# Overlapping the start-up normalisation and the layer-1 depthwise convolution across chunks on the Vector and Scalar engines

A Trainium2 kernel in raw Bass, reviewed for correctness before it was run.

## The reference

~~~python
import jax, jax.numpy as jnp
from jax import lax
import numpy as np
D_MODEL = 1024
BATCH = 1
SEQ = 512
DEPTH = 2
DEC_BATCH = 8
DEC_SEQ = 4
PAST_LEN = 2048
PAGE_SIZE = 128
HEAD_DIM = 64
D_A = D_MODEL // 2
D_B = D_MODEL // 2
N_HEADS_B = D_B // HEAD_DIM
CONV_A = 3
D_C = D_MODEL
CONV_C = 31
D_FF = ((8 * D_MODEL // 3 + 127) // 128) * 128
CONV_FFN = 3
Q_BLOCK = 128
N_EVEN = (DEPTH + 1) // 2
N_ODD = DEPTH // 2
EPS = 1e-6
D_IN0 = 3 * D_A + 3 * D_B + N_HEADS_B
kernel_name = 'hybrid_shortconv_fox_conformer_convffn_step'
def rmsnorm(x, g):
    xf = x.astype(jnp.float32)
    y = xf * lax.rsqrt(jnp.mean(xf * xf, axis=-1, keepdims=True) + EPS)
    return (y * g.astype(jnp.float32)).astype(x.dtype)
def layernorm(x, g, b):
    xf = x.astype(jnp.float32)
    mu = jnp.mean(xf, axis=-1, keepdims=True)
    xc = xf - mu
    y = xc * lax.rsqrt(jnp.mean(xc * xc, axis=-1, keepdims=True) + EPS)
    return (y * g.astype(jnp.float32) + b.astype(jnp.float32)).astype(x.dtype)
def causal_dwconv(u, hist, w):
    ext = jnp.concatenate([hist.astype(u.dtype), u], axis=1)
    y = lax.conv_general_dilated(ext, w[:, None, :].astype(u.dtype), window_strides=(1,),
                                 padding='VALID', dimension_numbers=('NWC', 'WIO', 'NWC'),
                                 feature_group_count=u.shape[-1])
    return y, ext[:, ext.shape[1] - (w.shape[0] - 1):]
def ab_inputs(x, hist, norm_g, w_in, b_f, conv_w, q_g, k_g):
    bsz, t = x.shape[0], x.shape[1]
    h = rmsnorm(x, norm_g) @ w_in
    splits = [D_A, 2 * D_A, 3 * D_A, 3 * D_A + D_B, 3 * D_A + 2 * D_B, 3 * D_A + 3 * D_B]
    gb, gc, hv, q, k, v, fl = jnp.split(h, splits, axis=-1)
    yc, new_hist = causal_dwconv(gc * hv, hist, conv_w)
    y_a = gb * yc
    q = rmsnorm(q.reshape(bsz, t, N_HEADS_B, HEAD_DIM), q_g)
    k = rmsnorm(k.reshape(bsz, t, N_HEADS_B, HEAD_DIM), k_g)
    v = v.reshape(bsz, t, N_HEADS_B, HEAD_DIM)
    logf = jax.nn.log_sigmoid((fl + b_f).astype(jnp.float32))
    return y_a, q, k, v, logf, new_hist
def fox_attend(q, k, v, cq, ck, q_pos, k_pos):
    s = jnp.einsum('bqhd,bkhd->bhqk', q, k, preferred_element_type=jnp.float32) * (HEAD_DIM ** -0.5)
    s = s + (jnp.transpose(cq, (0, 2, 1))[:, :, :, None] - jnp.transpose(ck, (0, 2, 1))[:, :, None, :])
    s = jnp.where(k_pos[None, :] <= q_pos[:, None], s, -jnp.inf)
    p = jax.nn.softmax(s, axis=-1)
    return jnp.einsum('bhqk,bkhd->bqhd', p.astype(v.dtype), v)
def fox_prompt(q, k, v, logf):
    bsz, s_len, h, d = q.shape
    c = jnp.cumsum(logf, axis=1)
    nb = s_len // Q_BLOCK
    qb = q.reshape(bsz, nb, Q_BLOCK, h, d).transpose(1, 0, 2, 3, 4)
    cb = c.reshape(bsz, nb, Q_BLOCK, h).transpose(1, 0, 2, 3)
    k_pos = jnp.arange(s_len)
    def block(args):
        qi, ci, i = args
        q_pos = i * Q_BLOCK + jnp.arange(Q_BLOCK)
        return fox_attend(qi, k, v, ci, c, q_pos, k_pos)
    out = lax.map(block, (qb, cb, jnp.arange(nb)))
    return out.transpose(1, 0, 2, 3, 4).reshape(bsz, s_len, h * d)
def fox_sample(q, k_new, v_new, logf_new, k_pool, v_pool, logf_pool, page_table):
    bsz, t, h, d = q.shape
    p_len = page_table.shape[1] * PAGE_SIZE
    k_all = jnp.concatenate([k_pool[page_table].reshape(bsz, p_len, h, d).astype(k_new.dtype), k_new], axis=1)
    v_all = jnp.concatenate([v_pool[page_table].reshape(bsz, p_len, h, d).astype(v_new.dtype), v_new], axis=1)
    lf_all = jnp.concatenate([logf_pool[page_table].reshape(bsz, p_len, h).astype(jnp.float32), logf_new], axis=1)
    c = jnp.cumsum(lf_all, axis=1)
    q_pos = p_len + jnp.arange(t)
    k_pos = jnp.arange(p_len + t)
    out = fox_attend(q, k_all, v_all, c[:, p_len:], c, q_pos, k_pos)
    return out.reshape(bsz, t, h * d)
def conformer_conv(x, hist, norm_g, w_pw1, b_pw1, conv_w, conv_b, ln_g, ln_b, w_pw2):
    a, g = jnp.split(rmsnorm(x, norm_g) @ w_pw1 + b_pw1, 2, axis=-1)
    u = a * jax.nn.sigmoid(g)
    y, new_hist = causal_dwconv(u, hist, conv_w)
    y = layernorm(y + conv_b, ln_g, ln_b)
    return jax.nn.silu(y) @ w_pw2, new_hist
def conv_ffn(x, hist, norm_g, w_up, conv_w, w_down):
    gate, val = jnp.split(rmsnorm(x, norm_g) @ w_up, 2, axis=-1)
    gconv, new_hist = causal_dwconv(gate, hist, conv_w)
    return (jax.nn.silu(gconv) * val) @ w_down, new_hist
def setup_inputs(seed: int = 0) -> dict:
    key = jax.random.key(seed)
    ks = jax.random.split(key, 32)
    n_pages = PAST_LEN // PAGE_SIZE
    n_used = DEC_BATCH * n_pages
    n_pool = n_used + n_used // 4
    def nrm(k, shape, scale):
        return jax.random.normal(k, shape, jnp.float32) * scale
    return {
        'x_prompt': nrm(ks[0], (BATCH, SEQ, D_MODEL), 1.0),
        'x_sample': nrm(ks[1], (DEC_BATCH, DEC_SEQ, D_MODEL), 1.0),
        'cache_k': nrm(ks[2], (N_EVEN, n_pool, PAGE_SIZE, N_HEADS_B, HEAD_DIM), 1.0),
        'cache_v': nrm(ks[3], (N_EVEN, n_pool, PAGE_SIZE, N_HEADS_B, HEAD_DIM), 1.0),
        'cache_logf': jax.nn.log_sigmoid(3.0 + nrm(ks[4], (N_EVEN, n_pool, PAGE_SIZE, N_HEADS_B), 1.0)),
        'page_table': jax.random.permutation(ks[5], n_pool)[:n_used].reshape(DEC_BATCH, n_pages).astype(jnp.int32),
        'state_conv_a': nrm(ks[6], (N_EVEN, DEC_BATCH, CONV_A - 1, D_A), 1.0),
        'state_conv_c': nrm(ks[7], (N_ODD, DEC_BATCH, CONV_C - 1, D_C), 1.0),
        'state_ffn': nrm(ks[8], (DEPTH, DEC_BATCH, CONV_FFN - 1, D_FF), 1.0),
        'norm_mix0': 1.0 + nrm(ks[9], (N_EVEN, D_MODEL), 0.02),
        'w_in0': nrm(ks[10], (N_EVEN, D_MODEL, D_IN0), D_MODEL ** -0.5),
        'b_forget': 3.0 + nrm(ks[11], (N_EVEN, N_HEADS_B), 0.1),
        'conv_a_w': nrm(ks[12], (N_EVEN, CONV_A, D_A), CONV_A ** -0.5),
        'q_norm': 1.0 + nrm(ks[13], (N_EVEN, HEAD_DIM), 0.02),
        'k_norm': 1.0 + nrm(ks[14], (N_EVEN, HEAD_DIM), 0.02),
        'w_out0': nrm(ks[15], (N_EVEN, D_A + D_B, D_MODEL), (D_A + D_B) ** -0.5),
        'norm_mix1': 1.0 + nrm(ks[16], (N_ODD, D_MODEL), 0.02),
        'w_pw1': nrm(ks[17], (N_ODD, D_MODEL, 2 * D_C), D_MODEL ** -0.5),
        'b_pw1': nrm(ks[18], (N_ODD, 2 * D_C), 0.02),
        'conv_c_w': nrm(ks[19], (N_ODD, CONV_C, D_C), CONV_C ** -0.5),
        'conv_c_b': nrm(ks[20], (N_ODD, D_C), 0.02),
        'ln_c_g': 1.0 + nrm(ks[21], (N_ODD, D_C), 0.02),
        'ln_c_b': nrm(ks[22], (N_ODD, D_C), 0.02),
        'w_pw2': nrm(ks[23], (N_ODD, D_C, D_MODEL), D_C ** -0.5),
        'norm_ffn': 1.0 + nrm(ks[24], (DEPTH, D_MODEL), 0.02),
        'w_up': nrm(ks[25], (DEPTH, D_MODEL, 2 * D_FF), D_MODEL ** -0.5),
        'conv_ffn_w': nrm(ks[26], (DEPTH, CONV_FFN, D_FF), CONV_FFN ** -0.5),
        'w_down': nrm(ks[27], (DEPTH, D_FF, D_MODEL), D_FF ** -0.5),
    }
def reference(x_prompt, x_sample, cache_k, cache_v, cache_logf, page_table, state_conv_a,
              state_conv_c, state_ffn, norm_mix0, w_in0, b_forget, conv_a_w, q_norm, k_norm,
              w_out0, norm_mix1, w_pw1, b_pw1, conv_c_w, conv_c_b, ln_c_g, ln_c_b, w_pw2,
              norm_ffn, w_up, conv_ffn_w, w_down):
    yp, ys = x_prompt, x_sample
    pca, sca, pk, sk, pv, sv, plf, slf, pcc, scc, pff, sff = ([] for _ in range(12))
    for layer in range(DEPTH):
        i = layer // 2
        if layer % 2 == 0:
            zero_a = jnp.zeros((yp.shape[0], CONV_A - 1, D_A), yp.dtype)
            ya, q, k, v, lf, ha = ab_inputs(yp, zero_a, norm_mix0[i], w_in0[i], b_forget[i],
                                            conv_a_w[i], q_norm[i], k_norm[i])
            yb = fox_prompt(q, k, v, lf)
            yp = yp + jnp.concatenate([ya, yb.astype(ya.dtype)], axis=-1) @ w_out0[i]
            pca.append(ha); pk.append(k); pv.append(v); plf.append(lf)
            ya, q, k, v, lf, ha = ab_inputs(ys, state_conv_a[i], norm_mix0[i], w_in0[i], b_forget[i],
                                            conv_a_w[i], q_norm[i], k_norm[i])
            yb = fox_sample(q, k, v, lf, cache_k[i], cache_v[i], cache_logf[i], page_table)
            ys = ys + jnp.concatenate([ya, yb.astype(ya.dtype)], axis=-1) @ w_out0[i]
            sca.append(ha); sk.append(k); sv.append(v); slf.append(lf)
        else:
            zero_c = jnp.zeros((yp.shape[0], CONV_C - 1, D_C), yp.dtype)
            mp, hc = conformer_conv(yp, zero_c, norm_mix1[i], w_pw1[i], b_pw1[i], conv_c_w[i],
                                    conv_c_b[i], ln_c_g[i], ln_c_b[i], w_pw2[i])
            yp = yp + mp
            pcc.append(hc)
            ms, hc = conformer_conv(ys, state_conv_c[i], norm_mix1[i], w_pw1[i], b_pw1[i], conv_c_w[i],
                                    conv_c_b[i], ln_c_g[i], ln_c_b[i], w_pw2[i])
            ys = ys + ms
            scc.append(hc)
        zero_f = jnp.zeros((yp.shape[0], CONV_FFN - 1, D_FF), yp.dtype)
        fp, hf = conv_ffn(yp, zero_f, norm_ffn[layer], w_up[layer], conv_ffn_w[layer], w_down[layer])
        yp = yp + fp
        pff.append(hf)
        fs, hf = conv_ffn(ys, state_ffn[layer], norm_ffn[layer], w_up[layer], conv_ffn_w[layer], w_down[layer])
        ys = ys + fs
        sff.append(hf)
    return (yp, ys,
            jnp.stack(pca), jnp.stack(sca),
            jnp.stack(pk), jnp.stack(sk),
            jnp.stack(pv), jnp.stack(sv),
            jnp.stack(plf), jnp.stack(slf),
            jnp.stack(pcc), jnp.stack(scc),
            jnp.stack(pff), jnp.stack(sff))
_drawn_inputs = setup_inputs
def setup_inputs(seed=0):
    import zlib
    import numpy as np
    out = dict(_drawn_inputs(seed))
    spreads = {}
    factors = {'q_norm': 8.0,
     'k_norm': 2.933,
     'b_pw1': 2.722,
     'conv_c_b': 3.29,
     'ln_c_g': 5.359,
     'ln_c_b': 6.418}
    for name, (base, spread) in spreads.items():
        noise = np.random.default_rng([zlib.crc32(name.encode()), seed]).standard_normal(out[name].shape)
        drawn = base * np.exp(spread * noise) if base else spread * noise
        out[name] = __import__('jax').numpy.asarray(drawn.astype(out[name].dtype))
    for name, factor in factors.items():
        out[name] = (out[name] * factor).astype(out[name].dtype)
    return out
~~~

## The kernel before

This version passed the check below.

Parts that the change does not touch are left out, as marked.

~~~python
from contextlib import ExitStack, contextmanager
import concourse.bass as bass
from concourse import mybir
F32 = mybir.dt.float32
F32R = mybir.dt.float32r
I32 = mybir.dt.int32
ALU = mybir.AluOpType
ACT = mybir.ActivationFunctionType
AX = mybir.AxisListType
ds = bass.ds
P = 128
D = 1024
DC = D // P
TP = 512
NB, NT = 8, 4
TS = NB * NT
T = TP + TS
HT = T // 2
NH, HD = 8, 64
PG = 16
NPOOL = 160
DFF = 2816
FC = DFF // P
HALF = (12, 10)
CA, CF, CC = 3, 3, 31
PE_SHIFTS = list(range(0, 24, 2))
DVE_SHIFTS = [n for n in range(1, CC, 2)] + list(range(24, CC, 2))
PT = len(PE_SHIFTS)
CW = PE_SHIFTS[-1] + 1
EPS = 1e-6
MASKED = -1e30
SLOTS = 4
KS, VS = 8, 8
SCRATCH = 1024
NQ = T - TP
UT = (CC - 1) + TS
FT = 2 + 2 * NB
# ... lines 38 to 95 left out
def build(nc, a, o):
# ... lines 97 to 99 left out
    with ExitStack() as ctx:
        sem = lambda name: ctx.enter_context(nc.semaphore(name))
# ... lines 102 to 111 left out
        CH = T * 4
# ... lines 113 to 219 left out
        pair = [nc.alloc_psum_tensor(f"pair{n}", [P, 2, 512], F32) for n in range(2)]
        psum_s = nc.alloc_psum_tensor("psum_s", [P, 2, 512], F32)
        bank = [nc.alloc_psum_tensor(f"bank{n}", [P, 512], F32) for n in range(2)]
# ... lines 223 to 270 left out
        R = {}
# ... lines 272 to 275 left out
        XN = dict(init=0, **{p.name: p.group0 for p in order if p.residual})
        NORM = dict(init=0, out=1, down01=2, pw2=3)
        SUM = dict(init=0, out=1, down01=2, mean=3, var=4, pw2=5)
        SQ = dict(init=0, out=1, down01=2, var=3, pw2=4)
        GAIN = dict(init=("mix0", 0), out=("ffn", 0), down01=("mix1", 0), pw2=("ffn", DC))
        HB = dict(out=0, up0=8, pw2=8 + FC, up1=16 + FC)
# ... lines 282 to 303 left out
        def _(sp):
# ... lines 305 to 420 left out
            n_out.append(n_out[0])
            sp.wait_ge(s_slab, ph["down01"].slab1)
            for k in range(2):
                sp.dma_start(c_row[:, k, :], a["state_conv_c"][0, 4 * k:4 * k + 4].rearrange("b t d -> (b t) d"))\
# ... lines 425 to 428 left out
            for i in range(2):
                for j in range(4):
                    load(ph["pw2"], i, j, cols(a["w_pw2"][0], i * 512 + j * P))
            sp.wait_ge(s_rowsd, R["conv_c"] + 2)
            out(o["p_conv_c"][0, 0], u_row[0:CC - 1, :])
            for b in range(NB):
# ... lines 435 to 447 left out
        def _(pool):
# ... lines 449 to 477 left out
            g.tensor_tensor(fw_l[:, :, :], fw[:, :, :], fw_h[:, :, :].bitcast(F32), ALU.subtract).then_inc(s_fw, 1)
            def split_low(turn, slot, tiles):
                n = tiles * P
                pool.wait_ge(s_hi, turn * 4 + (slot + 1))
                g.tensor_tensor(w_l[:, slot, 0:n], w_raw[:, slot, 0:n], w_h[:, slot, 0:n].bitcast(F32),
                                ALU.subtract).then_inc(s_lo, 1)
            for slot in range(3):
                split_low(0, slot, DC)
            for phase in (ph["qkv"], ph["gates"]):
# ... lines 487 to 489 left out
                turns(pool, phase, turn)
            pool.wait_ge(s_slab, ph["gates"].slab1)
            g.memset(blocks[:, :], 1.0).then_inc(s_blk, 1)
            for k, (step, base, row) in enumerate(((-NT, 0, 1), (NT, NT - 1, -1))):
# ... lines 494 to 507 left out
            def ffn(l):
                for half in range(2):
                    pu, pd = ph[f"up{l}{half}"], ph[f"down{l}{half}"]
                    def turn(i, last):
                        for j in range(4):
                            ahead(split_low, pu, i, j, last)
                            if j % 2:
                                k = i * 2 + (l * FC + half * HALF[0] + j // 2)
                                pool.wait_ge(s_sl, k + 1)
                                pool.wait_ge(s_r, SQ["out" if l == 0 else "pw2"] + 1)
                                pool.wait_ge(s_free, pu.group(i, j) - 3)
                                g.tensor_tensor(sr[:, j // 2, :], sl[:, j // 2, :], r_all[:, :], ALU.mult)\
                                 .then_inc(s_sr, 1)
# ... lines 521 to 530 left out
                        if phase is ph["pw1"] and j % 2:
                            pool.wait_ge(s_uh, i * 2 + (j // 2 + 1))
                            g.tensor_tensor(u_l[:, j // 2, 0:TP], u[:, j // 2, 0:TP], u_h[:, j // 2, 0:TP].bitcast(F32),
                                            ALU.subtract).then_inc(s_ul, 1)
                turns(pool, phase, turn)
            ffn(1)
        @block.scalar
        def _(act):
            A = nc.scalar.activation
            def apart(i):
                if not isinstance(i, int):
                    act.wait_ge(s_cst, 15)
            def split_high(turn, slot, tiles):
                n = tiles * P
                act.wait_ge(s_raw[slot], turn * 16 + 16)
                if not (isinstance(turn, int) and turn == 0):
                    act.wait_ge(s_slab, turn * 4 + (slot - 3))
                A(w_h[:, slot, 0:n], w_raw[:, slot, 0:n], ACT.Copy).then_inc(s_hi, 1)
            def norm_work(stage, m, b):
                name, g0 = GAIN[stage]
                act.wait_ge(s_xnew, m + (XN[stage] + 1))
                if not (isinstance(m, int) and m < 2):
                    act.wait_ge(s_ss, m + 9 * SUM[stage])
                apart(m)
                A(sq[:, b, :], x[:, ds(m, 1), :].rearrange("p a t -> p (a t)"), ACT.Square).then_inc(s_sq, 1)
                A(xa_h[:, ds(m, 1), :].rearrange("p a t -> p (a t)"), x[:, ds(m, 1), :].rearrange("p a t -> p (a t)"),
                  ACT.Copy, scale=par(name, m + g0)).then_inc(s_xhi, 1)
            def root(k):
                act.wait_ge(s_var, k + 1)
                A(r_all[:, :], r_all[:, :], ACT.Sqrt).then_inc(s_rt, 1)
            act.wait_ge(s_miscd, 1)
            for m in range(DC):
                norm_work("init", m, m % 2)
            for slot in range(3):
                split_high(0, slot, DC)
            act.wait_ge(s_fw, 32)
            A(fw_h[:, :, :], fw[:, :, :], ACT.Copy).then_inc(s_fw, 1)
            root(0)
            for i in range(3):
                for j in range(4):
                    ahead(split_high, ph["qkv"], i, j, i == 2)
            act.wait_ge(s_fz, 1)
            A(fe[:, :], fz[:, :], ACT.Abs).then_inc(s_fe, 1)
            act.wait_ge(s_fe, 1)
            A(fe[:, :], fe[:, :], ACT.Exp, scale=-1.0).then_inc(s_fe, 1)
            act.wait_ge(s_fe, 2)
            A(fe[:, :], fe[:, :], ACT.Ln, bias=1.0).then_inc(s_fe, 1)
            for i in range(3):
                for j in range(4):
                    ahead(split_high, ph["gates"], i, j, i == 2)
                    c = 4 * i + j
                    if c < 8:
                        act.wait_ge(s_free, c + 1)
                        if c >= 2:
                            act.wait_ge(s_misc, 6 + c - 2)
                        A(sq[:, c % 2, :], qkv[:, c, :], ACT.Square).then_inc(s_qsq, 1)
                        act.wait_ge(s_hv, c + 1)
                        A(tmp[:, c % 2, :], tmp[:, c % 2, :], ACT.Sqrt).then_inc(s_hrt, 1)
                    else:
                        m = c - 8
                        act.wait_ge(s_ya, m + 1)
                        A(h_h[:, m, :], g4[:, m, :], ACT.Copy).then_inc(s_hhi, 1)
            for h in range(NH):
                act.wait_ge(s_cbp, h + 1)
                A(cb[:, h, :], bank[(h + 1) % 2][:, :], ACT.Copy).then_inc(s_cb, 1)
            for t in range(5):
                for kv in range(2):
                    n = P if t < 4 else TS
# ... lines 599 to 610 left out
            one = lambda ap: ap.rearrange("p a t -> p (a t)")
            def batch_exps(b, par):
                act.wait_ge(s_sm, b + 1)
                A(pr[:, :, :], sc[:, :, :], ACT.Exp).then_inc(s_p, 1)
                act.wait_ge(s_p, b + 1)
                A(pr_h[:, par, :, :], pr[:, :, :], ACT.Copy).then_inc(s_ph, 1)
            def batch_q(b, bb):
                for dst, src in ((qs_h, q_diag[:, :, :, :]), (qs_l, qd_l[:, :, :, :].bitcast(F32))):
# ... lines 619 to 706 left out
            def ffn(l):
                root(SQ["out" if l == 0 else "pw2"])
                for half in range(2):
                    pu, pd = ph[f"up{l}{half}"], ph[f"down{l}{half}"]
                    def turn(i, last):
                        for j in range(4):
# ... lines 713 to 720 left out
                            else:
                                act.wait_ge(s_free, pu.group(i, j) + 1)
                                apart(i)
                                A(h_h[:, ds(i * 2 + b, 1), :].rearrange("p a t -> p (a t)"), tmp[:, b, :],
# ... lines 725 to 735 left out
            def diagonals(c, b):
                if not (isinstance(c, int) and c < 2):
                    act.wait_ge(s_cvp, c - 1)
                apart(c)
                for n, shift in enumerate(PE_SHIFTS):
# ... lines 741 to 743 left out
            def turn(i, last):
                for j in range(4):
# ... lines 746 to 748 left out
                    if j % 2:
                        c, b = i * 2 + j // 2, j // 2
                        act.wait_ge(s_free, ph["pw1"].group(i, j) + 1)
                        apart(i)
                        A(sg[:, b, :], sg[:, b, :], ACT.Sigmoid, bias=par("b_pw1", c + DC)).then_inc(s_sig, 1)
                        act.wait_ge(s_u, c + 1)
                        A(u_h[:, b, 0:TP], u[:, b, 0:TP], ACT.Copy).then_inc(s_uh, 1)
            turns(act, ph["pw1"], turn, peel=1)
            for q in range(2):
                rows_of(512, UT, R["conv_c"] + q, u_row[:, q * 512:q * 512 + 512])
            for m in range(DC):
                act.wait_ge(s_xc, m + 1)
                if m >= 2:
                    act.wait_ge(s_ss, 9 * SUM["var"] + m)
                A(sq[:, m % 2, :], yc[:, m, :], ACT.Square).then_inc(s_sq, 1)
            root(SQ["var"])
            for m in range(DC):
                act.wait_ge(s_ty, m + 1)
                if m >= 2:
                    act.wait_ge(s_hlo, HB["pw2"] + m - 1)
                A(tmp[:, m % 2, :], yc[:, m, :], ACT.Silu, scale=par("ln_g", m), bias=par("ln_b", m)).then_inc(s_s32, 1)
                act.wait_ge(s_s32, m + 1)
                A(h_h[:, m, :], tmp[:, m % 2, :], ACT.Copy).then_inc(s_hhi, 1)
            residual(ph["pw2"], "pw2")
            ffn(1)
# ... lines 774 to 781 left out
        def _(dve):
            V = nc.vector
            st = Steps()
            flat = lambda ap: ap.rearrange("p a t -> p (a t)")
            def after():
                dve.wait_ge(s_dve, st.now())
            dve.wait_ge(s_misc, 1)
            V.tensor_copy(params[:, :], bank[0][:, 0:n_rows]).then_inc(s_miscd, 1)
            dve.wait_ge(s_miscd, 1)
            def clear_sum(n):
                if n:
                    dve.wait_ge(s_stat, n)
                V.memset(ssum[:, :], 0.0).then_inc(s_ss, 1)
            def norm_work(stage, m, b):
                name, g0 = GAIN[stage]
                dve.wait_ge(s_sq, m + (8 * SQ[stage] + 1))
                dve.wait_ge(s_ss, m + (9 * SUM[stage] + 1))
                V.tensor_tensor(ssum[:, :], ssum[:, :], sq[:, b, :], ALU.add).then_inc(s_ss, 1)
                dve.wait_ge(s_xhi, m + (8 * NORM[stage] + 1))
                V.scalar_tensor_tensor(flat(xa_l[:, ds(m, 1), :]), flat(x[:, ds(m, 1), :]), par(name, m + g0),
                                       flat(xa_h[:, ds(m, 1), :]).bitcast(F32), ALU.mult, ALU.subtract)\
                 .then_inc(s_xlo, 1)
            def inv_rms(k, n):
                dve.wait_ge(s_stat, n + 1)
                V.tensor_scalar(halves(r_all[:, :]), psum_s[:, :, 0:HT], 1.0 / D, EPS, ALU.mult, ALU.add)\
                 .then_inc(s_var, 1)
                dve.wait_ge(s_rt, k + 1)
                V.reciprocal(r_all[:, :], r_all[:, :]).then_inc(s_r, 1)
                dve.wait_ge(s_r, k + 1)
            def scaled(dst, s, b):
                dve.wait_ge(s_slab, s + 1)
                V.tensor_tensor(halves(dst), gview(b), halves(r_all[:, :]), ALU.mult).then_inc(s_free, 1)
            clear_sum(0)
            for m in range(DC):
                dve.wait_ge(s_tp, m + 1)
                V.tensor_copy(x[:, m, 0:TP], pair[m % 2][:, 0, :]).then_inc(s_dve, 1)
                st.tick()
                V.tensor_copy(x[:, m, TP:T], pair[m % 2][:, 1, 0:TS]).then_inc(s_xnew, 1)
                dve.wait_ge(s_xnew, m + 1)
                after()
                norm_work("init", m, m % 2)
            dve.wait_ge(s_misc, 2)
            V.tensor_copy(ext_a[:, :, :, 0:CA - 1],
                          bank[1][:, 0:8 * NB].rearrange("p (c b t) -> p c b t", c=4, b=NB)).then_inc(s_miscd, 1)
            inv_rms(0, 0)
            for g in range(4):
                scaled(qkv[:, g, :], g, g % 2)
            dve.wait_ge(s_misc, 3)
            V.tensor_copy(lf_k[:, :, :].rearrange("p (s h) g -> p s (h g)", s=2), psum_s[:, :, :]).then_inc(s_miscd, 1)
            V.memset(suf[:, :, PG - 1:PG], 0.0).then_inc(s_dve, 1)
            st.tick()
            dve.wait_ge(s_miscd, 3)
            for p in range(PG - 2, -1, -1):
                after()
                V.tensor_tensor(suf[:, :, p:p + 1], suf[:, :, p + 1:p + 2], lf_k[:, :, p + 1:p + 2], ALU.add)\
                 .then_inc(s_dve if p else s_suf, 1)
                if p:
                    st.tick()
            for g in range(4, 8):
                scaled(qkv[:, g, :], g, g % 2)
            dve.wait_ge(s_misc, 4)
            for half in range(2):
                V.tensor_copy(dk[:, :, :, 4 * half:4 * half + 4].rearrange("p b g h -> p h (b g)"),
                              psum_s[:, half, :].rearrange("p (h g) -> p h g", h=4)).then_inc(s_miscd, 1)
            V.memset(seg[:, :], 1.0).then_inc(s_dve, 1)
            st.tick()
            after()
            V.memset(seg[:, TP:T].rearrange("p (b t) -> p b t", t=NT)[:, :, 0:1], 0.0).then_inc(s_dve, 1)
            st.tick()
            for g in range(8, 12):
                scaled(qkv[:, g, :], g, g % 2)
            dve.wait_ge(s_misc, 5)
            V.tensor_tensor(halves(fz[:, :]), psum_s[0:NH, :, 0:HT], halves(r_all[0:NH, :]), ALU.mult)\
             .then_inc(s_miscd, 1)
            dve.wait_ge(s_miscd, 6)
            V.tensor_scalar(fz[:, :], fz[:, :], b_f, None, ALU.add).then_inc(s_fz, 1)
            dve.wait_ge(s_fe, 3)
            V.scalar_tensor_tensor(logf[:, :], fz[:, :], 0.0, fe[:, :], ALU.min, ALU.subtract).then_inc(s_dve, 1)
            st.tick()
            after()
            V.tensor_tensor_scan(cum[:, :], seg[:, :], logf[:, :], 0.0, ALU.mult, ALU.add).then_inc(s_cum, 1)
            dve.wait_ge(s_cum, 1)
            V.tensor_tensor(cnm[:, :, :], ident[0:NH, 0:NH].unsqueeze(2).to_broadcast([NH, NH, TS]),
                            cum[:, TP:T].unsqueeze(1).to_broadcast([NH, NH, TS]), ALU.mult).then_inc(s_cum, 1)
            def head_norm(c):
                dve.wait_ge(s_misc, 6 + c)
# ... lines 868 to 871 left out
                dve.wait_ge(s_hrt, c + 1)
                V.reciprocal(tmp[:, c % 2, :], tmp[:, c % 2, :]).then_inc(s_dve, 1)
                st.tick()
                after()
                V.scalar_tensor_tensor(qkv[:, c, :], qkv[:, c, :], params[:, prow["qk"][0] + c // 4:prow["qk"][0] + c // 4 + 1],
                                       tmp[:, c % 2, :], ALU.mult, ALU.mult).then_inc(s_qk, 1)
            for c in range(4):
                scaled(u4[:, c, :], 12 + c, c % 2)
                head_norm(c)
            for c in range(4):
                scaled(ssum[:, :], 16 + c, c % 2)
                dve.wait_ge(s_free, 17 + c)
                V.tensor_tensor(u4[:, c, :], ssum[:, :], u4[:, c, :], ALU.mult).then_inc(s_dve, 1)
                st.tick()
                after()
# ... lines 887 to 890 left out
                for tap in range(CA - 1, -1, -1):
# ... lines 892 to 895 left out
                    if k == 0:
                        V.tensor_scalar(yp, u4[:, c, 0:TP], w, None, ALU.mult).then_inc(s_dve, 1)
                        V.tensor_scalar(ys, es, w, None, ALU.mult).then_inc(s_dve, 1)
                    else:
                        V.scalar_tensor_tensor(yp, u4[:, c, 0:TP - k], w, yp, ALU.mult, ALU.add).then_inc(s_dve, 1)
                        V.scalar_tensor_tensor(ys, es, w, ys, ALU.mult, ALU.add).then_inc(s_dve, 1)
                    st.tick()
                    st.tick()
# ... lines 904 to 908 left out
            for c in range(4):
                scaled(ssum[:, :], 20 + c, c % 2)
                dve.wait_ge(s_free, 21 + c)
                V.tensor_tensor(g4[:, c, :], ssum[:, :], g4[:, c, :], ALU.mult).then_inc(s_ya, 1)
                dve.wait_ge(s_hhi, c + 1)
                V.tensor_tensor(h_l[:, c, :], g4[:, c, :], h_h[:, c, :].bitcast(F32), ALU.subtract).then_inc(s_hlo, 1)
# ... lines 915 to 929 left out
            for h in range(NH):
                if h >= 2:
                    dve.wait_ge(s_cbp, h - 1)
                V.tensor_scalar(cmask[:, h % 2, :], cum[:, 0:TP], ident[0:NH, h:h + 1], None, ALU.mult).then_inc(s_cm, 1)
            dve.wait_ge(s_qk, 8)
            for c in range(4):
                for hh in range(2):
                    V.tensor_scalar(q_diag[HD * hh:HD * hh + HD, c, :, NT * hh:NT * hh + NT],
                                    qkv[HD * hh:HD * hh + HD, c, TP:T].rearrange("p (b t) -> p b t", t=NT),
                                    HD ** -0.5, None, ALU.mult).then_inc(s_qd, 1)
            V.tensor_tensor(nbias[:, :, :, :], nbias[:, :, :, :],
                            cns.unsqueeze(1).unsqueeze(3).to_broadcast([TS, NB, NH, NT]), ALU.subtract)\
# ... lines 942 to 944 left out
            def attended(i):
                dve.wait_ge(s_po, i * 8 + 8)
                V.tensor_scalar(flat(qkv[:, ds(i, 1), 0:TP]), psum_s[:, 1, :], 1.0, None, ALU.mult).then_inc(s_pod, 1)
            def bias(b, w):
                n = (w + 1) * P
                dve.wait_ge(s_s, b * 4 + (w + 1))
                V.scalar_tensor_tensor(sb[:, w, 0:n], pb[2][:, 0:n], small[:, ds(b + (160 + w * NH), 1)],
                                       flat(cb[:, ds(b, 1), 0:n]), ALU.add, ALU.subtract).then_inc(s_sbr, 1)
                dve.wait_ge(s_sbr, b * 4 + (w + 1))
                V.tensor_tensor(sb[:, w, n - P:n], sb[:, w, n - P:n], causal[:, :], ALU.add).then_inc(s_dve, 1)
                st.tick()
                after()
                V.tensor_reduce(rmax[:, w:w + 1], sb[:, w, 0:n], AX.X, ALU.max, negate=True).then_inc(s_sb, 1)
            def norm(b, w):
                n = (w + 1) * P
# ... lines 960 to 962 left out
                after()
                V.tensor_scalar(sb[:, w, 0:n], sb[:, w, 0:n], rinv[:, w:w + 1], None, ALU.mult).then_inc(s_pn, 1)
            wide = lambda ap, n: ap.unsqueeze(1).to_broadcast([P, n, 32])
            def logits(b):
                dve.wait_ge(s_sc, b + 1)
                V.tensor_tensor(sc[:, 0:PG, :].rearrange("p g (h q) -> p (g h) q", q=NT),
                                psum_s[:, 0, :].rearrange("p (g q) -> p g q", q=NT),
                                dk[:, ds(b, 1), :, :].rearrange("p b g h -> p (b g h)").unsqueeze(2)
                                .to_broadcast([P, PG * NH, NT]), ALU.add).then_inc(s_dve, 1)
                st.tick()
                V.tensor_tensor(sc[0:TS, PG, :], bank[1][0:TS, 256:288],
# ... lines 974 to 1015 left out
            def placed(b):
                dve.wait_ge(s_ow, b + 1)
                V.tensor_scalar(qkv[:, 0:4, ds(b * NT + TP, NT)], bank[1][:, 320:336].rearrange("p (c t) -> p c t", t=NT),
                                1.0, None, ALU.mult).then_inc(s_owr, 1)
            V.tensor_reduce(pick, ident[0:TS, 0:TS].rearrange("p (h t) -> p t h", t=NT), AX.X, ALU.add).then_inc(s_pick, 1)
            dve.wait_ge(s_qd, 9)
            V.tensor_tensor(qd_l[:, :, :, :], q_diag[:, :, :, :], qd_h[:, :, :, :].bitcast(F32), ALU.subtract)\
# ... lines 1023 to 1071 left out
            def residual(phase, stage):
# ... lines 1073 to 1075 left out
                with dve.Fori(0, phase.turns) as i:
                    for q in range(per_turn):
                        m = i * per_turn + q
                        dve.wait_ge(s_slab, phase.slab(i, (q + 1) * phase.per_group - 1) + 1)
                        V.tensor_tensor(halves(flat(x[:, ds(m, 1), :])), gview(q % 2), halves(flat(x[:, ds(m, 1), :])),
                                        ALU.add).then_inc(s_xnew, 1)
                        dve.wait_ge(s_xnew, m + (XN[stage] + 1))
                        if stage in NORM:
                            norm_work(stage, m, q % 2)
            residual(ph["out"], "out")
            def ffn(l):
# ... lines 1087 to 1091 left out
                for half in range(2):
                    pu, pd = ph[f"up{l}{half}"], ph[f"down{l}{half}"]
                    with st.loop(dve, 0, pu.turns, 2 * 6) as i:
                        for b in range(2):
# ... lines 1096 to 1098 left out
                            scaled(gate[:, b, :], pu.slab(i, 2 * b), 0)
                            dve.wait_ge(s_free, pu.group(i, 2 * b) + 1)
                            V.tensor_copy(e(CF - 1, CF - 1 + NT), gate[:, b, TP:T].rearrange("p (b t) -> p b t", t=NT))\
                             .then_inc(s_dve, 1)
                            st.tick()
                            V.tensor_copy(flat(tail_f[:, ds(kc, 1), 0:2]), gate[:, b, TP - 2:TP]).then_inc(s_tail, 1)
                            after()
                            ys = cv[:, b, TP:T].rearrange("p (b t) -> p b t", t=NT)
                            for tap in range(CF - 1, -1, -1):
# ... lines 1108 to 1110 left out
                                if n == 0:
                                    V.tensor_scalar(yp, gate[:, b, 0:TP], w, None, ALU.mult).then_inc(s_dve, 1)
                                    st.tick()
                                    V.tensor_scalar(ys, e(tap, tap + NT), w, None, ALU.mult).then_inc(s_dve, 1)
                                    st.tick()
                                    after()
                                    continue
                                V.scalar_tensor_tensor(yp, gate[:, b, 0:TP - n], w, yp, ALU.mult, ALU.add)\
                                 .then_inc(s_dve, 1)
                                st.tick()
                                if n < CF - 1:
                                    V.scalar_tensor_tensor(ys, e(tap, tap + NT), w, ys, ALU.mult, ALU.add)\
                                     .then_inc(s_dve, 1)
                                    st.tick()
                                    after()
                                else:
                                    V.scalar_tensor_tensor(ys, e(tap, tap + NT), w, ys, ALU.mult, ALU.add)\
                                     .then_inc(s_cv, 1)
                            dve.wait_ge(s_slab, pu.slab(i, 2 * b + 1) + 1)
                            dve.wait_ge(s_sr, i * 2 + (l * FC + half * HALF[0] + b + 1))
                            V.tensor_tensor(halves(tmp[:, b, :]), gview(1), halves(sr[:, b, :]), ALU.mult).then_inc(s_free, 1)
                            dve.wait_ge(s_hhi, k + 1)
                            V.tensor_tensor(flat(h_l[:, ds(i * 2 + b, 1), :]), tmp[:, b, :],
                                            flat(h_h[:, ds(i * 2 + b, 1), :]).bitcast(F32), ALU.subtract).then_inc(s_hlo, 1)
                    if half == 1:
                        V.tensor_copy(tail_f[:, :, 2:FT].rearrange("p c (b t) -> p c b t", b=NB), ext_f[:, :, :, NT:])\
                         .then_inc(s_tail, 1)
                    residual(pd, f"down{l}{half}")
            ffn(0)
            for q in range(4):
                dve.wait_ge(s_fst, 2 + q)
                V.tensor_copy(ext_c[:, 2 * q:2 * q + 2, :, 0:CC - 1],
                              bank[q % 2][:, 0:480].rearrange("p (c b t) -> p c b t", c=2, b=NB)).then_inc(s_fstd, 1)
            inv_rms(SQ["down01"], SUM["down01"])
            clear_sum(SUM["mean"])
            dve.wait_ge(s_out, 16 * n_out[1])
            dve.wait_ge(s_cw, 1)
            V.tensor_tensor(cw_l[:, :], params[:, pe_taps:pe_taps + CW * DC], cw_h[:, :].bitcast(F32), ALU.subtract)\
             .then_inc(s_cw, 1)
            taps = params[:, prow["conv_c"][0]:prow["conv_c"][0] + CC * DC].rearrange("p (k c) -> p c k", c=DC)
            with st.loop(dve, 0, ph["pw1"].turns, 2 * (7 + CC - PT + 2)) as i:
                for b in range(2):
                    c = i * 2 + b
                    ue = lambda lo, hi: ext_c[:, ds(c, 1), :, lo:hi].rearrange("p a b t -> p (a b) t")
                    scaled(ua[:, b, :], ph["pw1"].slab(i, 2 * b), 0)
                    dve.wait_ge(s_slab, ph["pw1"].slab(i, 2 * b + 1) + 1)
                    V.tensor_tensor(halves(sg[:, b, :]), gview(1), halves(r_all[:, :]), ALU.mult).then_inc(s_free, 1)
                    dve.wait_ge(s_sig, c + 1)
                    V.scalar_tensor_tensor(u[:, b, :], ua[:, b, :], par("b_pw1", c), sg[:, b, :], ALU.add, ALU.mult)\
                     .then_inc(s_u, 1)
                    dve.wait_ge(s_u, c + 1)
                    V.tensor_copy(flat(tail_c[:, ds(c, 1), :]), u[:, b, T - UT:T]).then_inc(s_ux, 1)
                    V.tensor_copy(ue(CC - 1, CC - 1 + NT), u[:, b, TP:T].rearrange("p (b t) -> p b t", t=NT))\
                     .then_inc(s_dve, 1)
                    st.tick()
                    after()
                    for t in range(NT):
                        V.tensor_tensor(prod[:, :, :].rearrange("p (b t) k -> p b t k", t=NT)[:, :, t, :],
                                        ue(t, t + CC), taps[:, ds(c, 1), :].to_broadcast([P, NB, CC]), ALU.mult)\
                         .then_inc(s_dve, 1)
                        st.tick()
                    after()
                    V.tensor_reduce(flat(yc[:, ds(c, 1), TP:T]), prod[:, :, :], AX.X, ALU.add).then_inc(s_dve, 1)
                    st.tick()
                    after()
                    V.tensor_scalar(flat(yc[:, ds(c, 1), TP:T]), flat(yc[:, ds(c, 1), TP:T]), par("conv_cb", c), None,
                                    ALU.add).then_inc(s_dve, 1)
                    st.tick()
                    for k, n in enumerate(DVE_SHIFTS):
                        w = par("conv_c", c + (CC - 1 - n) * DC)
                        yp = (tmp, sg)[k % 2][:, b, n:TP]
                        if k < 2:
                            V.tensor_scalar(yp, u[:, b, 0:TP - n], w, None, ALU.mult).then_inc(s_dve, 1)
                        else:
                            dve.wait_ge(s_dve, st.now() - 1)
                            V.scalar_tensor_tensor(yp, u[:, b, 0:TP - n], w, yp, ALU.mult, ALU.add).then_inc(s_dve, 1)
                        st.tick()
                    after()
                    n0, n1 = DVE_SHIFTS[0:2]
                    V.tensor_tensor(tmp[:, b, n1:TP], tmp[:, b, n1:TP], sg[:, b, n1:TP], ALU.add)\
                     .then_inc(s_dve, 1)
                    st.tick()
                    after()
                    dve.wait_ge(s_cvp, c + 1)
                    V.tensor_scalar(flat(yc[:, ds(c, 1), 0:n0]), bank[b][:, 0:n0], par("conv_cb", c), None, ALU.add)\
                     .then_inc(s_dve, 1)
                    st.tick()
                    V.scalar_tensor_tensor(flat(yc[:, ds(c, 1), n0:TP]), bank[b][:, n0:TP], par("conv_cb", c),
                                           tmp[:, b, n0:TP], ALU.add, ALU.add).then_inc(s_cvr, 1)
                    dve.wait_ge(s_cvr, c + 1)
                    dve.wait_ge(s_ss, c + (9 * SUM["mean"] + 1))
                    V.tensor_tensor(ssum[:, :], ssum[:, :], flat(yc[:, ds(c, 1), :]), ALU.add).then_inc(s_ss, 1)
            dve.wait_ge(s_stat, SUM["mean"] + 1)
            V.tensor_scalar(halves(r_all[:, :]), psum_s[:, :, 0:HT], 1.0 / D, None, ALU.mult).then_inc(s_mu, 1)
            dve.wait_ge(s_mu, 1)
            clear_sum(SUM["var"])
            def add_squares(m):
                dve.wait_ge(s_sq, 8 * SQ["var"] + m + 1)
                dve.wait_ge(s_ss, 9 * SUM["var"] + m + 1)
                V.tensor_tensor(ssum[:, :], ssum[:, :], sq[:, m % 2, :], ALU.add).then_inc(s_ss, 1)
            for m in range(DC):
                V.tensor_tensor(yc[:, m, :], yc[:, m, :], r_all[:, :], ALU.subtract).then_inc(s_xc, 1)
                if m:
                    add_squares(m - 1)
            add_squares(DC - 1)
            inv_rms(SQ["var"], SUM["var"])
            for m in range(DC + 1):
                if m < DC:
                    dve.wait_ge(s_xc, m + 1)
                    V.tensor_tensor(yc[:, m, :], yc[:, m, :], r_all[:, :], ALU.mult).then_inc(s_ty, 1)
                if m:
                    dve.wait_ge(s_hhi, HB["pw2"] + m)
                    V.tensor_tensor(h_l[:, m - 1, :], tmp[:, (m - 1) % 2, :], h_h[:, m - 1, :].bitcast(F32), ALU.subtract)\
                     .then_inc(s_hlo, 1)
            residual(ph["pw2"], "pw2")
            ffn(1)
        @block.tensor
        def _(pe):
            mm, tr = nc.tensor.matmul, nc.tensor.transpose
            xa = lambda t: (xa_h[:, t, :], xa_l[:, t, :])
            hid = lambda t: (h_h[:, t, :], h_l[:, t, :])
            def slab(phase, i, j, moving, ready=None):
                first, last = j % phase.per_group == 0, j % phase.per_group == phase.per_group - 1
                s, g = phase.slab(i, j), phase.group(i, j)
                pe.wait_ge(s_lo, s + 1)
# ... lines 1236 to 1238 left out
                for t in range(phase.tiles):
# ... lines 1240 to 1244 left out
                    for n, (w, v) in enumerate(((wh, hi), (wh, lo), (wl, hi))):
                        for half in range(2):
                            ins = mm(out[:, half, 0:HT], w, v[:, half * HT:(half + 1) * HT],
                                     start=first and t == 0 and n == 0,
                                     stop=last and t == phase.tiles - 1 and n == 2)
                ins.then_inc(s_slab, 1)
            def bank_free(phase, i, q, g):
                if isinstance(i, int) and i == 0 and q < 2:
                    if phase is not order[0]:
                        before = order[order.index(phase) - 1]
                        pe.wait_ge(s_xnew if before.residual else s_free, before.group1 - 1 + q)
                else:
                    pe.wait_ge(s_xnew if phase.residual else s_free, g - 1)
            def sum_channels():
                for half in range(2):
# ... lines 1260 to 1268 left out
            for m in range(DC):
                if m >= 2:
                    pe.wait_ge(s_xnew, m - 1)
                for t in range(4):
                    tr(pair[m % 2][:, 0, t * P:(t + 1) * P], x_rows[:, t, m * P:(m + 1) * P], ident[:, :])
                tr(pair[m % 2][:, 1, 0:TS], x_rows[0:TS, 4, m * P:(m + 1) * P], ident[0:TS, 0:TS]).then_inc(s_tp, 1)
            pe.wait_ge(s_st, 16)
            for c in range(4):
                ins = tr(bank[1][:, c * 2 * NB:(c + 1) * 2 * NB], a_row[:, c * P:(c + 1) * P], ident[0:2 * NB, 0:2 * NB])
            ins.then_inc(s_misc, 1)
            pe.wait_ge(s_xnew, DC)
            p = ph["qkv"]
            for i in range(3):
                for j in range(4):
                    slab(p, i, j, xa, (lambda k: pe.wait_ge(s_xlo, k + 1)) if i == j == 0 else None)
                    if i == j == 0:
                        pe.wait_ge(s_ss, 9)
                        sum_channels()
                if i == 0:
# ... lines 1288 to 1582 left out
_INS = ["x_prompt", "x_sample", "cache_k", "cache_v", "cache_logf", "page_table", "state_conv_a", "state_conv_c",
# ... lines 1584 to 1586 left out
_OUTS = [("y_prompt", (1, TP, D)), ("y_sample", (NB, NT, D)),
# ... lines 1588 to 1593 left out
def kernel(**inputs):
# ... lines 1595 to 1599 left out
    for name in _INS:
        v = np.ascontiguousarray(inputs[name])
        arrays[f"in_{name}"] = v
        a[name] = nc.dram_tensor(f"in_{name}", v.shape, mybir.dt.from_np(v.dtype), kind="ExternalInput").ap()
    for name, shape in _OUTS:
        o[name] = nc.dram_tensor(f"out_{name}", shape, F32, kind="ExternalOutput").ap()
# ... lines 1606 to 1609 left out
~~~

## The change

The change removes stalls where the Vector engine waits for another engine. At start-up, Vector evacuates the next transposed chunk of `x` before it does the norm work of the previous one, and Scalar rounds the first three weight slots between norm chunks instead of after them all. In the `pw1` phase the tail of each convolution chunk becomes `combine`. It runs one chunk later, after the next chunk's gate product is handed to Scalar, so the sigmoid and the PE convolution overlap with it. The first turn is peeled, the loop runs from turn 1, and a last `combine(DC - 1, 1)` drains the pipeline.

~~~diff
--- before.py
+++ after.py
@@ -560,10 +560,10 @@
                 A(r_all[:, :], r_all[:, :], ACT.Sqrt).then_inc(s_rt, 1)
             act.wait_ge(s_miscd, 1)
             for m in range(DC):
                 norm_work("init", m, m % 2)
-            for slot in range(3):
-                split_high(0, slot, DC)
+                if m in (2, 4, 6):
+                    split_high(0, m // 2 - 1, DC)
             act.wait_ge(s_fw, 32)
             A(fw_h[:, :, :], fw[:, :, :], ACT.Copy).then_inc(s_fw, 1)
             root(0)
             for i in range(3):
@@ -811,16 +811,17 @@
             def scaled(dst, s, b):
                 dve.wait_ge(s_slab, s + 1)
                 V.tensor_tensor(halves(dst), gview(b), halves(r_all[:, :]), ALU.mult).then_inc(s_free, 1)
             clear_sum(0)
-            for m in range(DC):
-                dve.wait_ge(s_tp, m + 1)
-                V.tensor_copy(x[:, m, 0:TP], pair[m % 2][:, 0, :]).then_inc(s_dve, 1)
-                st.tick()
-                V.tensor_copy(x[:, m, TP:T], pair[m % 2][:, 1, 0:TS]).then_inc(s_xnew, 1)
-                dve.wait_ge(s_xnew, m + 1)
-                after()
-                norm_work("init", m, m % 2)
+            for m in range(DC + 1):
+                if m < DC:
+                    dve.wait_ge(s_tp, m + 1)
+                    V.tensor_copy(x[:, m, 0:TP], pair[m % 2][:, 0, :]).then_inc(s_dve, 1)
+                    st.tick()
+                    V.tensor_copy(x[:, m, TP:T], pair[m % 2][:, 1, 0:TS]).then_inc(s_xnew, 1)
+                if m:
+                    dve.wait_ge(s_xnew, m)
+                    norm_work("init", m - 1, (m - 1) % 2)
             dve.wait_ge(s_misc, 2)
             V.tensor_copy(ext_a[:, :, :, 0:CA - 1],
                           bank[1][:, 0:8 * NB].rearrange("p (c b t) -> p c b t", c=4, b=NB)).then_inc(s_miscd, 1)
             inv_rms(0, 0)
@@ -1147,60 +1148,69 @@
             dve.wait_ge(s_cw, 1)
             V.tensor_tensor(cw_l[:, :], params[:, pe_taps:pe_taps + CW * DC], cw_h[:, :].bitcast(F32), ALU.subtract)\
              .then_inc(s_cw, 1)
             taps = params[:, prow["conv_c"][0]:prow["conv_c"][0] + CC * DC].rearrange("p (k c) -> p c k", c=DC)
-            with st.loop(dve, 0, ph["pw1"].turns, 2 * (7 + CC - PT + 2)) as i:
-                for b in range(2):
-                    c = i * 2 + b
-                    ue = lambda lo, hi: ext_c[:, ds(c, 1), :, lo:hi].rearrange("p a b t -> p (a b) t")
-                    scaled(ua[:, b, :], ph["pw1"].slab(i, 2 * b), 0)
-                    dve.wait_ge(s_slab, ph["pw1"].slab(i, 2 * b + 1) + 1)
-                    V.tensor_tensor(halves(sg[:, b, :]), gview(1), halves(r_all[:, :]), ALU.mult).then_inc(s_free, 1)
-                    dve.wait_ge(s_sig, c + 1)
-                    V.scalar_tensor_tensor(u[:, b, :], ua[:, b, :], par("b_pw1", c), sg[:, b, :], ALU.add, ALU.mult)\
-                     .then_inc(s_u, 1)
-                    dve.wait_ge(s_u, c + 1)
-                    V.tensor_copy(flat(tail_c[:, ds(c, 1), :]), u[:, b, T - UT:T]).then_inc(s_ux, 1)
-                    V.tensor_copy(ue(CC - 1, CC - 1 + NT), u[:, b, TP:T].rearrange("p (b t) -> p b t", t=NT))\
+            def combine(c, b):
+                after()
+                n0, n1 = DVE_SHIFTS[0:2]
+                V.tensor_tensor(tmp[:, b, n1:TP], tmp[:, b, n1:TP], sg[:, b, n1:TP], ALU.add)\
+                 .then_inc(s_dve, 1)
+                st.tick()
+                after()
+                dve.wait_ge(s_cvp, c + 1)
+                V.tensor_scalar(flat(yc[:, ds(c, 1), 0:n0]), bank[b][:, 0:n0], par("conv_cb", c), None, ALU.add)\
+                 .then_inc(s_dve, 1)
+                st.tick()
+                V.scalar_tensor_tensor(flat(yc[:, ds(c, 1), n0:TP]), bank[b][:, n0:TP], par("conv_cb", c),
+                                       tmp[:, b, n0:TP], ALU.add, ALU.add).then_inc(s_cvr, 1)
+                dve.wait_ge(s_cvr, c + 1)
+                dve.wait_ge(s_ss, c + (9 * SUM["mean"] + 1))
+                V.tensor_tensor(ssum[:, :], ssum[:, :], flat(yc[:, ds(c, 1), :]), ALU.add).then_inc(s_ss, 1)
+            def chunk(i, b):
+                c = i * 2 + b
+                known = isinstance(c, int)
+                ue = lambda lo, hi: ext_c[:, ds(c, 1), :, lo:hi].rearrange("p a b t -> p (a b) t")
+                scaled(ua[:, b, :], ph["pw1"].slab(i, 2 * b), 0)
+                dve.wait_ge(s_slab, ph["pw1"].slab(i, 2 * b + 1) + 1)
+                V.tensor_tensor(halves(sg[:, b, :]), gview(1), halves(r_all[:, :]), ALU.mult).then_inc(s_free, 1)
+                if not (known and c == 0):
+                    combine(c - 1, 1 - b)
+                dve.wait_ge(s_sig, c + 1)
+                V.scalar_tensor_tensor(u[:, b, :], ua[:, b, :], par("b_pw1", c), sg[:, b, :], ALU.add, ALU.mult)\
+                 .then_inc(s_u, 1)
+                dve.wait_ge(s_u, c + 1)
+                V.tensor_copy(flat(tail_c[:, ds(c, 1), :]), u[:, b, T - UT:T]).then_inc(s_ux, 1)
+                V.tensor_copy(ue(CC - 1, CC - 1 + NT), u[:, b, TP:T].rearrange("p (b t) -> p b t", t=NT))\
+                 .then_inc(s_dve, 1)
+                st.tick()
+                after()
+                for t in range(NT):
+                    V.tensor_tensor(prod[:, :, :].rearrange("p (b t) k -> p b t k", t=NT)[:, :, t, :],
+                                    ue(t, t + CC), taps[:, ds(c, 1), :].to_broadcast([P, NB, CC]), ALU.mult)\
                      .then_inc(s_dve, 1)
                     st.tick()
-                    after()
-                    for t in range(NT):
-                        V.tensor_tensor(prod[:, :, :].rearrange("p (b t) k -> p b t k", t=NT)[:, :, t, :],
-                                        ue(t, t + CC), taps[:, ds(c, 1), :].to_broadcast([P, NB, CC]), ALU.mult)\
-                         .then_inc(s_dve, 1)
-                        st.tick()
-                    after()
-                    V.tensor_reduce(flat(yc[:, ds(c, 1), TP:T]), prod[:, :, :], AX.X, ALU.add).then_inc(s_dve, 1)
+                after()
+                V.tensor_reduce(flat(yc[:, ds(c, 1), TP:T]), prod[:, :, :], AX.X, ALU.add).then_inc(s_dve, 1)
+                st.tick()
+                after()
+                V.tensor_scalar(flat(yc[:, ds(c, 1), TP:T]), flat(yc[:, ds(c, 1), TP:T]), par("conv_cb", c), None,
+                                ALU.add).then_inc(s_dve, 1)
+                st.tick()
+                for k, n in enumerate(DVE_SHIFTS):
+                    w = par("conv_c", c + (CC - 1 - n) * DC)
+                    yp = (tmp, sg)[k % 2][:, b, n:TP]
+                    if k < 2:
+                        V.tensor_scalar(yp, u[:, b, 0:TP - n], w, None, ALU.mult).then_inc(s_dve, 1)
+                    else:
+                        dve.wait_ge(s_dve, st.now() - 1)
+                        V.scalar_tensor_tensor(yp, u[:, b, 0:TP - n], w, yp, ALU.mult, ALU.add).then_inc(s_dve, 1)
                     st.tick()
-                    after()
-                    V.tensor_scalar(flat(yc[:, ds(c, 1), TP:T]), flat(yc[:, ds(c, 1), TP:T]), par("conv_cb", c), None,
-                                    ALU.add).then_inc(s_dve, 1)
-                    st.tick()
-                    for k, n in enumerate(DVE_SHIFTS):
-                        w = par("conv_c", c + (CC - 1 - n) * DC)
-                        yp = (tmp, sg)[k % 2][:, b, n:TP]
-                        if k < 2:
-                            V.tensor_scalar(yp, u[:, b, 0:TP - n], w, None, ALU.mult).then_inc(s_dve, 1)
-                        else:
-                            dve.wait_ge(s_dve, st.now() - 1)
-                            V.scalar_tensor_tensor(yp, u[:, b, 0:TP - n], w, yp, ALU.mult, ALU.add).then_inc(s_dve, 1)
-                        st.tick()
-                    after()
-                    n0, n1 = DVE_SHIFTS[0:2]
-                    V.tensor_tensor(tmp[:, b, n1:TP], tmp[:, b, n1:TP], sg[:, b, n1:TP], ALU.add)\
-                     .then_inc(s_dve, 1)
-                    st.tick()
-                    after()
-                    dve.wait_ge(s_cvp, c + 1)
-                    V.tensor_scalar(flat(yc[:, ds(c, 1), 0:n0]), bank[b][:, 0:n0], par("conv_cb", c), None, ALU.add)\
-                     .then_inc(s_dve, 1)
-                    st.tick()
-                    V.scalar_tensor_tensor(flat(yc[:, ds(c, 1), n0:TP]), bank[b][:, n0:TP], par("conv_cb", c),
-                                           tmp[:, b, n0:TP], ALU.add, ALU.add).then_inc(s_cvr, 1)
-                    dve.wait_ge(s_cvr, c + 1)
-                    dve.wait_ge(s_ss, c + (9 * SUM["mean"] + 1))
-                    V.tensor_tensor(ssum[:, :], ssum[:, :], flat(yc[:, ds(c, 1), :]), ALU.add).then_inc(s_ss, 1)
+            chunk(0, 0)
+            chunk(0, 1)
+            with st.loop(dve, 1, ph["pw1"].turns, 2 * (7 + CC - PT + 2)) as i:
+                chunk(i, 0)
+                chunk(i, 1)
+            combine(DC - 1, 1)
             dve.wait_ge(s_stat, SUM["mean"] + 1)
             V.tensor_scalar(halves(r_all[:, :]), psum_s[:, :, 0:HT], 1.0 / D, None, ALU.mult).then_inc(s_mu, 1)
             dve.wait_ge(s_mu, 1)
             clear_sum(SUM["var"])
~~~

## The check

The check is the build for the chip, then a run in the instruction-level simulator with its race detector on. The run must end, and the outputs must be finite and agree with the reference within bounds. The ways it can end:

A. it passes
B. a data race: two accesses to the same memory (SBUF, PSUM or DRAM) that nothing orders, a PSUM bank conflict among them
C. a semaphore race: a wait that different increments can meet, or an increment or clear that is not ordered with a wait and can change what the wait sees
D. deadlock or hang: instructions wait on each other for ever, whether the build finds the cycle, the simulator stops, or the run times out
E. NaN or inf turns up in an output or on the way
F. wrong values: finite, but they differ from the reference by more than the check allows
G. a read of memory that was never written or still holds another tile's data, or an access out of bounds
H. the build refuses the kernel: no space, an operand or instruction that the hardware rules do not allow, or a check of the builder such as low-precision accumulation
I. the chip stops the program with an error

## The review, before the run

**Start-up, dropped `after()`.** `norm_work("init", m - 1, …)` reads all of `x[:, m-1, :]`. The first copy increments `s_dve` and the second `s_xnew`, and only `dve.wait_ge(s_xnew, m)` remains. The Trainium skill's VectorE page says a same-engine read-after-write needs a semaphore. Here the wait is on a later instruction of the same in-order queue.

The earlier, passing kernel already relied on that at least twice:
- Scalar read the whole chunk after `s_xnew` alone.
- The `ssum` add read `yc[:, c, 0:n0]` (counted by `s_dve`) after waiting only for `s_cvr`.

So this is safe.

**Start-up, progress.**
- Scalar at `m >= 2` needs `s_ss >= m`, which is `norm_work(m-2)`: the clear gives 1 and chunk 0 gives 2.
- Vector copies chunk m after `norm_work(m-2)`, so Scalar is fed.
- PE rewrites `pair[m % 2]` after `s_xnew >= m-1`, when both copies of chunk m-2 are done.
- Trip `m == DC` runs norm 7 with `s_xnew >= 8`. Ticks stay at 8.
- `sq` keeps its two-deep guard.

**Start-up, early splits.** `m in (2, 4, 6)` gives slots 0, 1, 2 in the old order, so `s_hi` still counts 1, 2, 3. PE does not infer `xa_h` from `s_hi`, because the first slab waits `s_xlo` per tile. Two things lie in omitted code. The first three weight loads must not wait for later init work, or Scalar and SP would deadlock. `w_h` must also not share bytes with `x_rows`. The layer-0 hidden buffers are idle then, so there is little pressure for such sharing.

**Convolution, order.** `combine(c-1)` still precedes `u(c)`, the tail copy and the taps. It moves only behind the `ua` and `sg` products of chunk c.
- `tmp`, `sg`: combine uses half `1-b`; the new product and Scalar's sigmoid use half `b`. Half `b` was last read by `combine(c-2)`, one chunk earlier.
- `u[b]`, `u_h`, `u_l`: chunk c-2's Scalar and Pool readers finish before conv(c-2), which `s_cvp` covered in `combine(c-2)`; Vector's own taps, which read `u[b]` too, were covered by the `after()` there.
- `bank[1-b]`: read after `s_cvp >= c`, released by `s_cvr = c`. The `s_cvr` sequence is unchanged, so PE's reuse guard means the same.
- `gview`: released by `s_free` no later than before.
- `yc`, `ssum`: combine begins with `after()`, covering the sample-column write. The `s_ss` wait for c-1 is 28+(c-1), and each combine adds one. Eight combines reach 36.

**Deadlock.** The new edge is that combine(c-1) follows slabs 2c and 2c+1. Those need groups 2c-2 and 2c-1 freed, which chunk c-1 did before anything blocking. Conv(c-1) needs `u(c-1)`, already produced. Scalar's block on `s_u >= c+1` existed before in the same relation to combine(c-1).

**Step counts.** A chunk has 7 + 19 = 26 ticks plus 2 in combine. Chunk 0 gives 26 and chunk 1 gives 28, so the loop starts at base 54. Three trips of 56 give 222, and the last combine reaches 224 = 4 × 56, as before. The declared `2 * (7 + CC - PT + 2)` is 56, matching the body.

**Least trust.** `st.loop(dve, 1, …)`: `Steps.loop` is not shown. If it forms `base + i*per` without subtracting the lower bound, `after()` waits 56 too high on the first looped trip and hangs. The helper takes the lower bound explicitly, like `Fori`, which suggests it is handled.

**Indices, layout and numerics.** In the loop, c-1 spans 1 to 6, inside the eight chunks. `ds` and `par` with plain integers are already used by `norm_work`. Shapes are unchanged. Arithmetic and accumulation order are unchanged, so no numeric shift or new uninitialised read appears.

Chances: A 87%, B 4%, C 1%, D 4%, E 0.5%, F 1.5%, G 0.5%, H 1%, I 0.5%.

Forecast: A

## The result

The version passed the check.

## Which parts matter

Each of these was run through the same check:

- the change without its part at lines 564 to 565 (from `for slot in range(3):`) of the kernel before: passed the check
- the change without its part at lines 815 to 822 (from `for m in range(DC):`) of the kernel before: passed the check
- the change without its part at lines 1151 to 1202 (from `with st.loop(dve, 0, ph["pw1"].turns, 2 * (7 + CC - PT + 2)) as i:`) of the kernel before: passed the check

## Why

The version passed, and it also passed with each of the three parts left out in turn. So no part depends on another for its correctness. All orderings below were accepted by the race detector.

**Start-up on Vector.** The new code drops `after()`, so the first copy's `s_dve` tick is no longer waited on before the norm work. What remains ahead of that work is `dve.wait_ge(s_xnew, m)`. The m-th increment belongs to the second copy of chunk `m - 1`. That copy comes after the first one in the same in-order Vector queue, so in this check its completion stood for both. Scalar already read the whole chunk on `act.wait_ge(s_xnew, m + (XN[stage] + 1))`, which covers the same single increment. Inside `norm_work`, Vector reads `x` after its wait on `s_xhi`, which Scalar raises after that same wait, so the chunk's second copy is covered by this path as well.

The trip `m == DC` does only the norm of chunk 7. Had the range stayed at `DC`, that chunk would get no norm work. `s_ss` would then stop at 8, while the PE's `pe.wait_ge(s_ss, 9)` stands before the first `sum_channels()` (not run).

**Start-up on Scalar.** `m in (2, 4, 6)` gives slots 0, 1 and 2, so `s_hi` still rises 1, 2, 3 in slot order. `pool.wait_ge(s_hi, turn * 4 + (slot + 1))` therefore keeps its meaning. The code that loads the first weight slots is left out. The pass shows that those loads do not wait for the later norm chunks.

**Halves and banks in the convolution.** `combine(c - 1, 1 - b)` uses the other half of `tmp`, `sg` and `bank` than chunk c, whose gate product writes `sg[:, b, :]`. The last reader of half `b` was `combine(c - 2)`, one chunk earlier, and it waited at `dve.wait_ge(s_cvr, c + 1)`, in its own numbering, before its `ssum` add. Passing `b` in place of `1 - b` would read the wrong bank and meet Scalar's in-place Sigmoid on `sg` (not run).

**Progress.** In Vector's code, the two `s_slab` waits of chunk c now stand before `combine(c - 1)`. Both groups of chunk `c - 1` were freed before that. If the PE waited for `s_cvr >= c` ahead of chunk c's slabs, the two engines would block each other. With two banks, convolution c needs only `s_cvr >= c - 1` for its bank. The PE's own line is left out, and the pass shows that no such cycle exists.

In the old order, Vector finished `combine(c - 1)` before it freed chunk c's groups. Everything convolution `c - 1` needs therefore already came earlier than that point, and it still does.

**Counts.** One chunk makes 7 + 19 = 26 ticks, and a combine makes 2.
- Peeled turn: 26 + 28 = 54.
- Three looped turns of 56 bring the total to 222.
- The last combine brings it to 224, which is the old 4 × 56.

The body therefore matches the declared `2 * (7 + CC - PT + 2)` although its contents are rotated. Eight combines raise `s_ss` from 28 to 36. Without `combine(DC - 1, 1)` chunk 7 would miss the mean, and the count would end at 35 (not run).

**Peel.** `if not (known and c == 0)` skips a combine only for a plain integer 0. A loop from 0 would have emitted a combine for chunk -1 on its first trip (not run).

**Not settled.** `Steps.loop` is not printed. The pass shows that it handles a lower bound of 1, but not by which formula. The runs say nothing about time saved.

## On a chip

The pass leaves open whether the chip shows the same visibility for `x[:, m - 1, 0:TP]`, whose writer's own `s_dve` tick is no longer waited on before the norm work. The Trainium skill's VectorE page says that a semaphore or one intervening Vector instruction removed the stale read it measured, and here the second copy and the `s_xnew` wait stand between. No chip run is shown.

## The review in hindsight

The forecast was right. Two steps decided it: counting 54, 222 and 224 ticks against the declared 56 per turn, and following `tmp`, `sg` and `bank` by halves through `combine(c - 1, 1 - b)`. The review also closed the dropped `after()` by finding that Scalar already trusted `s_xnew` alone for the same bytes.

It put least trust in `st.loop(dve, 1, …)`, whose body is not printed. The result answers that worry.

The deadlock paragraph is a little thin. It lists what slabs 2c and 2c+1 and convolution `c - 1` need, but does not say that a PE wait on `s_cvr >= c` before chunk c's slabs would close a cycle. The review follows `bank` by halves, and with two banks the bank itself does not call for such a wait.

## What to carry to other kernels

When the tail of a loop body is moved into the next trip, recount the step counter over prologue, body and epilogue. The declared count must equal the ticks that one trip of the new body makes, and the ticks of the peeled part and the drain must be counted as well, as 54 + 168 + 2 does here. Check that no buffer the delayed tail still uses is rewritten by the next trip's work now placed ahead of it (here the halves of `tmp`, `sg` and `bank` alternate by parity), and that no producer waits for the tail before feeding the waits now placed ahead of it. The Trainium skill's VectorE page warns that a same-engine read-after-write needs a semaphore, so when a wait is dropped, name the remaining wait that covers the writer.
